# A change to a kernel

A Trainium2 kernel in raw Bass. Each change is traced through the code before it is run; then its result is given, and at the end why.

## The inputs

From the reference program:

~~~python
D_MODEL = 1024
BATCH = 1
SEQ = 512
DEPTH = 1
GLA_HEADS = 4
GLA_DK = D_MODEL // 2 // GLA_HEADS
GLA_DV = D_MODEL // GLA_HEADS
GLA_QK_W = GLA_HEADS * GLA_DK
GLA_V_W = GLA_HEADS * GLA_DV
GLA_GATE_RANK = 16
GLA_GATE_NORMALIZER = 16.0
GLA_LOG_GATE_MIN = -0.5
GLA_CHUNK = 64
SWA_HEADS = 8
SWA_KV_HEADS = 2
SWA_HEAD_DIM = 128
SWA_Q_W = SWA_HEADS * SWA_HEAD_DIM
SWA_KV_W = SWA_KV_HEADS * SWA_HEAD_DIM
SWA_WINDOW = 128
SWA_BLOCK = 128
ROPE_THETA = 10000.0
D_FF = -(-8 * D_MODEL // (3 * 256)) * 256
NORM_EPS = 1e-6
IN_SPLITS = (GLA_QK_W, GLA_QK_W, GLA_V_W, GLA_V_W, GLA_GATE_RANK, GLA_GATE_RANK,
             SWA_Q_W, SWA_KV_W, SWA_KV_W, D_MODEL, D_MODEL)
D_IN = sum(IN_SPLITS)
MEM_LEN = 256
DA_HEADS = 8
DA_HEAD_DIM = 64
DA_QK = DA_HEADS * 2 * DA_HEAD_DIM
DA_V = DA_HEADS * 2 * DA_HEAD_DIM
Q_BLOCK = 128
SSD_EXPAND = 2
SSD_INNER = SSD_EXPAND * D_MODEL
SSD_HEAD_DIM = 64
SSD_HEADS = SSD_INNER // SSD_HEAD_DIM
SSD_GROUPS = 4
SSD_STATE = 128
def setup_inputs(seed=0):
    out = dict(first_inputs(seed))
    for name, value in second_inputs(seed + 1).items():
        if name != "x":
            out[name + "_2"] = value
    return out
def setup_inputs(seed=0):
    import zlib
    import numpy as np
    out = dict(_drawn_inputs(seed))
    spreads = {}
    factors = {'gla_gate_bias_fwd': 8.0,
     'gla_gate_bias_bwd': 8.0,
     'gla_out_norm_g': 5.75,
     'swa_q_norm_g': 8.0,
     'swa_k_norm_g': 8.0,
     'swa_sinks': 8.0,
     'norm_ffn_g': 2.925,
     'ffn1_pre_g_2': 4.055,
     'ffn1_post_g_2': 5.74,
     'mix_pre_g_2': 2.84,
     'mix_post_g_2': 4.493,
     'b_gate_2': 8.0,
     'da_lambda_q1_2': 4.701,
     'da_lambda_k1_2': 8.0,
     'da_subln_g_2': 20.886,
     'ssd_conv_b_2': 4.117,
     'ssd_norm_g_2': 15.7,
     'xa_pre_g_2': 5.467,
     'xa_post_g_2': 25.931,
     'mem_norm_g_2': 3.531,
     'ffn2_pre_g_2': 40.06,
     'ffn2_post_g_2': 200.0,
     'ssd_D_2': 8.0}
    for name, (base, spread) in spreads.items():
        noise = np.random.default_rng([zlib.crc32(name.encode()), seed]).standard_normal(out[name].shape)
        drawn = base * np.exp(spread * noise) if base else spread * noise
        out[name] = __import__('jax').numpy.asarray(drawn.astype(out[name].dtype))
    for name, factor in factors.items():
        out[name] = (out[name] * factor).astype(out[name].dtype)
    return out
~~~

## The kernel

This version passes the check below. Parts that the changes do not touch are left out, as marked.

~~~python
from collections import namedtuple
from contextlib import ExitStack
import numpy as np
import concourse.bass as bass
from concourse import mybir
F32 = mybir.dt.float32
F32R = mybir.dt.float32r
ACT = mybir.ActivationFunctionType
ALU = mybir.AluOpType
AX = mybir.AxisListType.X
P = 128
S = 512
D = 1024
KC = D // P
EPS = 1e-6
SUBLN_EPS = 1e-5
EXP_LN_SET = "natural_log_exp_and_others"
# ... lines 18 to 24 left out
SSD_GROUPS, SSD_HEADS, SSD_P, SSD_STATE = 4, 32, 64, 128
XA_HEADS, XA_HD, MEM = 4, 256, 256
NT = S // P
# ... lines 28 to 31 left out
    cols, at = {}, 0
# ... lines 33 to 42 left out
        cols[name] = (at, n)
# ... lines 44 to 48 left out
def alloc(nc, ctx, c):
    def sb(name, shape, dt=F32):
        return ctx.enter_context(nc.sbuf_tensor(name, shape, dt))
# ... lines 52 to 55 left out
    c.raw = sb("w_raw", [P, 2, KC * P])
    c.w_hi = sb("w_hi", [P, 2, KC * P], F32R)
    c.w_lo = sb("w_lo", [P, 2, KC * P], F32R)
# ... lines 59 to 63 left out
    c.acc = [ctx.enter_context(nc.psum_tensor(f"acc{i}", [P, S], F32)) for i in range(2)]
    c.loaded = [[ctx.enter_context(nc.semaphore(f"w_loaded{i}_{h}")) for h in range(2)] for i in range(2)]
    c.hi_done = ctx.enter_context(nc.semaphore("w_hi_done"))
    c.lo_done = ctx.enter_context(nc.semaphore("w_lo_done"))
    c.used = ctx.enter_context(nc.semaphore("w_used"))
    c.acc_free = [ctx.enter_context(nc.semaphore(f"acc_free{i}")) for i in range(2)]
    c.stages = 0
    c.unit = 0
# ... lines 72 to 80 left out
def unit_halves(chunks):
    half = (chunks + 1) // 2
    return (0, slice(0, half * P)), (1, slice(half * P, chunks * P))
def load_unit(c, sp, slot, chunks, src, free=None, old=KC):
    for h, cols in unit_halves(chunks):
# ... lines 86 to 90 left out
def stream_loads(c, sp, stream, following, after=None):
# ... lines 92 to 106 left out
def split_hi(c, act, i, k, last=False):
# ... lines 108 to 112 left out
    for h, cols in unit_halves(chunks):
        act.wait_ge(c.loaded[k % 2][h], (c.unit // 2 + i * (n // 2) + k // 2 + 2) * 16)
        c.nc.scalar.activation(c.w_hi[:, k % 2, cols], c.raw[:, k % 2, cols], ACT.Copy).then_inc(c.hi_done, 1)
def split_lo(c, dve, i, k, last=False):
# ... lines 117 to 120 left out
    for h, cols in unit_halves(chunks):
# ... lines 122 to 124 left out
def wait_tile(c, eng, i, k):
    eng.wait_ge(c.used, c.unit + i * c.stream.n + k + 1)
def multiply_tile(c, pe, i, k0, t, parts, cols=slice(0, S), norm=None, between=None, keep=False):
# ... lines 128 to 152 left out
def wait_evacuated(c, eng, i, t):
    eng.wait_ge(c.acc_free[t % 2], c.tile // 2 + i * (c.stream.tiles // 2) + t // 2 + 2)
# ... lines 155 to 181 left out
    sem = lambda name: held.enter_context(c.nc.semaphore(tag + name))
# ... lines 183 to 185 left out
        phase = (stream, following, c.unit, c.tile)
        with ExitStack() as own:
            built = build(c, Scope(block, own), phase, *args)
        c.unit, c.tile = phase[2] + stream.rounds * stream.n, phase[3] + stream.rounds * stream.tiles
# ... lines 190 to 193 left out
    c.stream, c.following, c.unit, c.tile = phase
class MemoryNorm:
    def __init__(self, c, ctx, gain, source, hi, lo):
        sb, ps, sem = local(c, ctx)
# ... lines 198 to 200 left out
        self.loaded, self.squared, self.added, self.total, self.log_done, self.rstd_done, self.normed, self.hi_done, self.lo_done = (
            sem("mem_in"), sem("mem_squared"), sem("mem_added"), sem("mem_total"), sem("mem_log"), sem("mem_rstd"),
            sem("mem_normed"), sem("mem_hi"), sem("mem_lo"))
# ... lines 204 to 239 left out
        sem, sb = local(c, ctx)[2], local(c, room)[0]
# ... lines 241 to 243 left out
        self.hi_done, self.lo_done = sem("h_hi"), sem("h_lo")
# ... lines 245 to 283 left out
    def __init__(self, c, ctx, total, firsts, cols, slots, places=None, spots=None):
        sb, ps, sem = local(c, ctx)
        self.spots = spots
        self.c, self.total, self.firsts, self.slots, self.cols = c, total, firsts, slots, cols
# ... lines 288 to 311 left out
        sb, ps, sem = local(c, ctx)
        self.c, self.lam, self.bank = c, sb("lam", [P, LINE]), bank
        self.products, self.summed, self.exped, self.steps = sem("products"), sem("lam_sum"), sem("lam_exp"), sem("lam")
# ... lines 315 to 322 left out
    def exponentials(self, act):
        act.wait_ge(self.summed, 1)
        act.activation(self.lam[:, 4:6], self.bank[:, 0:2], ACT.Exp).then_inc(self.exped, 1)
# ... lines 326 to 333 left out
    phases, unit, tile = [], c.unit, c.tile
    for n, s in enumerate(order):
        phases.append((s, order[n + 1] if n + 1 < len(order) else following, unit, tile))
        unit, tile = unit + s.rounds * s.n, tile + s.rounds * s.tiles
    out_phase, up_phases, down_phase, last_phase = phases[0], phases[1::2], phases[2], phases[4]
    c.unit, c.tile = unit, tile
    sem, sb = local(c, ctx)[2], local(c, room)[0]
    root = LateRoot(c, ctx, room, banks[5])
    t = sb("gate_silu", [P, 2 * S])
    gate, silu = t[:, 0:S], t[:, S:2 * S]
# ... lines 344 to 346 left out
    gate_done, silu_done, up_done, hid_done, hid_hi_done, hid_lo_done = (
        sem("gate"), sem("silu"), sem("up"), sem("hid"), sem("hid_hi"), sem("hid_lo"))
# ... lines 349 to 353 left out
    mean_y, log_y, rooted_y, log_x, rooted_x, t_done, x_done, h_hi_done, h_lo_done, x_squared, x_added, x_squares_used = (
        sem("mean_y"), sem("log_y"), sem("root_y"), sem("log_x"), sem("root_x"), sem("t"), sem("x_halves"),
        sem("h_hi_halves"), sem("h_lo_halves"), sem("x_squared"), sem("x_added"), sem("x_squares_used"))
# ... lines 357 to 371 left out
        cols = HALVES[m]
# ... lines 373 to 415 left out
        for phase in phases:
# ... lines 417 to 444 left out
        for n, (_, cols) in enumerate(LAST):
# ... lines 446 to 493 left out
        for n, (row, cols) in enumerate(LAST):
# ... lines 495 to 556 left out
        for n, (row, cols) in enumerate(LAST):
# ... lines 558 to 584 left out
def front_programs(c, ctx, phase, inputs, gate_inputs, y_hi, y_lo):
    sb, ps, sem = local(c, ctx)
    x_in, small_in, ones_in, ident_in = inputs
    w_lr, up_in, keep_in, masks_in = gate_inputs
    H = GLA_HEADS
    v_tok, scores = sb("v_tok", [P, NT, 2 * P]), sb("scores", [P, NT, P])
    state, q_dec = sb("state", [P, 2, 3, 2 * P]), sb("q_dec", [P, 2, S])
    gate, sq, rstd, y = sb("gate", [P, 2, S]), sb("sq", [P, 2, S]), sb("rstd", [P, S]), sb("y", [P, 2, S])
# ... lines 593 to 601 left out
    X_PARTS = [(0, 1), (1, 2), (2, 4), (4, 6), (6, 8)]
# ... lines 603 to 610 left out
    low_done, lr_done, z_done, clamped, softplus, gated, cum_done = (
        sem("low"), sem("lr"), sem("z"), sem("clamped"), sem("softplus"), sem("gate_scaled"), sem("cum"))
    gate_raw, gate_done = sem("gate_raw"), sem("gate")
# ... lines 614 to 634 left out
    def sync(sp):
        enter(c, phase)
        def load_x(n):
            part = slice(*X_PARTS[n])
# ... lines 639 to 656 left out
    def tensor(pe):
        enter(c, phase)
        raw = [(y_hi, y_lo)]
        h = [(c.h_hi, c.h_lo)]
        def unit(i, u):
            multiply_tile(c, pe, 0, 6 * i + u, 6 * i + u, raw if i == 0 else h,
                          norm=Ready(h_lo_done, 0) if (i, u) == (1, 0) else None)
# ... lines 664 to 680 left out
        def mean_square():
# ... lines 682 to 726 left out
        def outputs(i):
            pe.wait_ge(masked, i + 1)
            pe.wait_ge(states, 6 * i + 6)
            for e in range(2):
                dv = slice(e * P, (e + 1) * P)
                for t in range(NT):
                    at = slice(t * P, (t + 1) * P)
                    inter = ([(0, t - 1)] if t > 0 else []) + ([(1, 2 - t)] if t < 3 else [])
                    pe.matmul(b[e][:, at], v_tok[:, t, dv], scores[:, t, :], start=True, stop=False)
                    for n, (d, s) in enumerate(inter):
                        mm = pe.matmul(b[e][:, at], state[:, d, s, dv], q_dec[:, d, at],
                                       start=False, stop=n == len(inter) - 1)
                mm.then_inc(out_done, 1)
# ... lines 740 to 750 left out
        multiply_tile(c, pe, 0, 1, 1, raw, between=lambda chunk: mean_square() if chunk == 2 else None)
# ... lines 752 to 789 left out
    def scalar(act):
# ... lines 791 to 809 left out
        def h_split(k):
            act.wait_ge(normed_done, k + 1)
            act.activation(c.h_hi[:, k, :], NORMED[k % 4], ACT.Copy).then_inc(h_hi_done, 1)
# ... lines 813 to 818 left out
        def exponentials(i):
            act.wait_ge(cum_done, 2 * (i + 1))
            if i > 0:
                act.wait_ge(states, 6 * i)
            for d in range(2):
                act.activation(decay[:, d, :], cum[:, i % 2, d, :], ACT.Exp).then_inc(exps, 1)
                act.activation(grow[:, d, :], cum[:, i % 2, d, :], ACT.Exp, scale=-1.0).then_inc(exps, 1)
        def value(i, e):
# ... lines 827 to 876 left out
        exponentials(0)
        h_split(3)
        h_split(4)
        split_hi(c, act, 0, 3)
# ... lines 881 to 894 stand in the diff
            wait_tile(c, act, 0, 6 * i)
            act.activation(q[:], c.acc[0][:], ACT.Copy, scale=float(GLA_DK) ** -0.5).then_inc(c.acc_free[0], 1)
            split_hi(c, act, 0, 6 * i)
            exponentials(i)
            wait_tile(c, act, 0, 6 * i + 1)
            act.activation(k_[:], c.acc[1][:], ACT.Copy).then_inc(c.acc_free[1], 1)
# ... lines 901 to 923 left out
    def vector(dve):
# ... lines 925 to 951 left out
        def h_split(k):
            dve.wait_ge(h_hi_done, k + 1)
            dve.tensor_tensor(c.h_lo[:, k, :], NORMED[k % 4], c.h_hi[:, k, :].bitcast(F32),
                              ALU.subtract).then_inc(h_lo_done, 1)
# ... lines 956 to 1103 left out
    last = (lambda pe: output_squares(pe, H - 1), lambda act: y_split_hi(act, H - 1), lambda dve: y_split_lo(dve, H - 1), y_lo_done)
    return Programs(sync, tensor, scalar, vector, None), last
class Attention:
    def __init__(self, c, ctx, keys, maps, dv, scale, bias, turns=2, places=None, banks=None):
        sb, ps, sem = local(c, ctx)
# ... lines 1109 to 1118 left out
            places = ([[sb(f"s{par}_{m}", [P, at * P]) for m in range(maps)] for par in range(2)], sb("pt", [P, at, P]))
        self.s, self.pt = places
        small = lambda name: sb(name, [P, 2, LINE // 2])[:, :, 0:self.n]
        self.ntop, self.den, self.rec = small("ntop"), small("den"), small("rec")
        self.turns = turns
# ... lines 1124 to 1128 left out
        self.turned, self.pt_done, self.outs, self.y_free = (
            sem("turned"), sem("pt"), sem("outs"), sem("y_free"))
# ... lines 1131 to 1161 left out
    def exponentials(self, act, g, par):
        for n in range(NT):
            count = self.keys[n][1] * P
            for m in range(self.maps):
                j = n * self.maps + m
                act.wait_ge(self.read, g * self.n + j + 3)
                s = self.s[par][m][:, self.at[n] * P:self.at[n] * P + count]
                act.activation(s, s, ACT.Exp, bias=self.ntop[:, par, j:j + 1], scale=-1.0,
                               accum_out=self.den[:, par, j:j + 1]).then_inc(self.exped, 1)
# ... lines 1171 to 1180 left out
    def take_transposes(self, act, g):
        act.wait_ge(self.outs, (g + 1) * self.dv)
        for n in range(NT):
            act.wait_ge(self.turned, 2 * NT + g * NT + n + 1)
            count = self.keys[n][1]
            act.activation(self.pt[:, self.at[n]:self.at[n] + count, :], self.turn[n % self.turns][:, 0:count * P],
                           ACT.Copy).then_inc(self.pt_done, 1)
    def outputs(self, pe, g, v_tok):
        pe.wait_ge(self.pt_done, self.turns + (g + 1) * NT)
        pe.wait_ge(self.y_free, (g + 1) * self.dv)
        for e in range(self.dv):
            for n in range(NT):
                first, count = self.keys[n]
                for a in range(count):
                    mm = pe.matmul(self.out[e][:, n * P:(n + 1) * P], v_tok(first + a, e), self.pt[:, self.at[n] + a, :],
                                   start=a == 0, stop=a == count - 1)
            mm.then_inc(self.outs, 1)
class GatedTiles:
    def __init__(self, c, ctx, y, out):
        sb, ps, sem = local(c, ctx)
# ... lines 1201 to 1220 left out
    def sigmoid(self, act, g):
        act.wait_ge(self.args, g + 1)
        act.activation(self.sig[:], self.sig[:], ACT.Exp).then_inc(self.done, 1)
# ... lines 1224 to 1231 left out
def swa_programs(c, ctx, phase, y_hi, y_lo, tables, y_gla, part, linear):
    sb, ps, sem = local(c, ctx)
    bias, cos, sin = sb("bias", [P, 3 * P]), sb("cos", [P, S]), sb("sin", [P, S])
    keys = swa_keys()
    att = Attention(c, ctx, keys, 1, 1, float(SWA_HD) ** -0.5,
                    lambda n: bias[:, (keys[n][0] - n + 1) * P:(keys[n][0] - n + 1 + keys[n][1]) * P])
    gated = GatedTiles(c, ctx, y_gla, part)
# ... lines 1239 to 1241 left out
    v, v_tok, sink_exp = sb("v", [P, S]), sb("v_tok", [P, NT, P]), sb("sink_exp", [P, 2, NT])
# ... lines 1243 to 1245 left out
        sem("tables"), sem("squared"), sem("total"), sem("log"), sem("rstd"), sem("normed"),
        sem("roped"), sem("mixed_free"))
    v_turned, v_done, sink_done, hi_done, chain, sinks_in = (
# ... lines 1249 to 1379 left out
    def vector(dve):
# ... lines 1381 to 1384 left out
        def body(i, last):
# ... lines 1386 to 1403 left out
            def weights(j):
                g, par = SWA_GRP * i + j, j % 2
                dve.wait_ge(att.exped, (g + 1) * NT)
                dve.wait_ge(sink_done, g + 1)
                chained(dve.tensor_tensor(att.den[:, par, :], att.den[:, par, :], sink_exp[:, par, :], ALU.add))
                chained(dve.reciprocal(att.rec[:, par, :], att.den[:, par, :]))
                for q in range(NT):
                    s = att.s[par][0][:, att.at[q] * P:(att.at[q] + keys[q][1]) * P]
                    dve.tensor_scalar(s, s, att.rec[:, par, q:q + 1], None, ALU.mult).then_inc(att.probs, 1)
# ... lines 1413 to 1447 left out
def mix_programs(c, ctx, phase, y, attended, before, out_hi, out_lo):
    sb, ps, sem = local(c, ctx)
    last_head, finish_hi, finish_lo, y_done = attended
    sig, total, term = sb("sig", [P, S]), sb("total", [P, 2, S]), sb("term", [P, S])
    sum_done, hi_done, lo_done = sem("sum"), sem("hi"), sem("lo")
# ... lines 1453 to 1499 left out
GH = SSD_HEADS // SSD_GROUPS
SUM, MINUS_SUM, DT, TO_END, WHOLE = range(5)
class SsdSteps:
    def __init__(self, c, ctx, tok, scratch, keep_in, last_in, banks, root):
        H = SSD_HEADS
        sb, ps, sem = local(c, ctx)
        self.c, self.tok, self.scratch, self.sources, self.root = c, tok, scratch, (keep_in[0:H, :], last_in), root
        self.keep, self.last = sb("keep", [H, S]), sb("last", [P, P])
# ... lines 1508 to 1510 left out
        self.tables_in, self.halved = sem("tables"), sem("projected_halves")
        self.act_done, self.dve_done, self.turn_done, self.tok_done, self.whole_done, self.stored = (
            sem("scalar_steps"), sem("vector_steps"), sem("turned"), sem("by_token"), sem("whole"), sem("stored"))
# ... lines 1514 to 1519 left out
    def store(self, sp):
        sp.wait_ge(self.dve_done, 9)
        sp.dma_start(self.scratch.rearrange("g j h s -> (g j h) s"), self.sums).then_inc(self.stored, 16)
# ... lines 1523 to 1529 left out
    def last_rows(self, pe):
        H = SSD_HEADS
        pe.wait_ge(self.tok_done, 1)
# ... lines 1533 to 1557 stand in the diff
        tok = self.tok
        act.wait_ge(self.dve_done, 10)
        act.activation(tok[:, :, TO_END], tok[:, :, TO_END], ACT.Exp).then_inc(self.tok_done, 1)
# ... lines 1561 to 1604 left out
def branch_programs(c, ctx, stream, following, places, y_hi, y_lo, causal, gain, part, steps, root_x, banks, lam, first_units, x_root):
    phase = (stream, following, c.unit, c.tile)
# ... lines 1607 to 1613 left out
    v_tok = sb("v_tok", [P, 2, NT, P])
# ... lines 1615 to 1618 left out
    gated, normed_done, h_hi_done, h_lo_done = sem("gated"), sem("normed"), sem("h_hi"), sem("h_lo")
    v_turned, squared, total, rstd_done, y_done, hi_done, lo_done, chain, scaled, v_done = (
# ... lines 1621 to 1640 left out
    def tensor(pe):
        enter(c, phase)
        h = [(c.h_hi, c.h_lo)]
        def unit(g, name):
            k = places[name, g]
            multiply_tile(c, pe, 0, k, k, h)
# ... lines 1647 to 1654 left out
        def outputs(g):
            pe.wait_ge(v_done, g + 1)
            att.outputs(pe, g, lambda kt, e: v_tok[:, g % 2, kt, :])
        def mean_square(g):
# ... lines 1659 to 1661 left out
        def value(j):
# ... lines 1663 to 1728 left out
    def scalar(act):
        enter(c, phase)
        def take_v_tok(g):
            act.wait_ge(v_turned, g + 1)
            act.activation(v_tok[:, g % 2], mixed[:], ACT.Copy).then_inc(mixed_free, 1)
            act.wait_ge(mixed_free, 2 * g + 1)
            act.sem_inc(v_done, 1)
        def square(g):
            act.wait_ge(att.outs, g + 2)
# ... lines 1738 to 1743 left out
        def y_split(g):
            act.wait_ge(y_done, g + 1)
# ... lines 1746 to 1759 stand in the diff
        att.start_act(act)
        for g in range(H):
            weights_hi(g, "q")
# ... lines 1763 to 1770 left out
            weights_hi(g, "k")
            if g > 0:
                square(g - 1)
            att.exponentials(act, g, g % 2)
            weights_hi(g, "v")
# ... lines 1776 to 1782 stand in the diff
                    weights_hi(n, "dt")
        att.take_transposes(act, H - 1)
# ... lines 1785 to 1796 stand in the diff
    def vector(dve):
        enter(c, phase)
        def take(g, name, to):
            k = places[name, g]
            wait_tile(c, dve, 0, k)
            dve.tensor_tensor(to, c.acc[k % 2][:], root_x[:], ALU.mult).then_inc(c.acc_free[k % 2], 1)
        def normalize(k):
            if k >= 4:
                dve.wait_ge(h_lo_done, k - 3)
            dve.scalar_tensor_tensor(normed[k % 4], c.x[:, k, :], vec(c, gain, k), root_x[:], ALU.mult, ALU.mult).then_inc(normed_done, 1)
        def low(k):
            dve.wait_ge(h_hi_done, k + 1)
            dve.tensor_tensor(c.h_lo[:, k, :], normed[k % 4], c.h_hi[:, k, :].bitcast(F32), ALU.subtract).then_inc(h_lo_done, 1)
# ... lines 1810 to 1812 left out
        def weights(g):
            par = g % 2
            dve.wait_ge(att.exped, (g + 1) * att.n)
            dve.reciprocal(att.rec[:, par, :], att.den[:, par, :]).then_inc(chain, 1)
            dve.wait_ge(chain, 2 * g + 1)
            second = att.rec[:, par, :].rearrange("p (n m) -> p n m", m=2)[:, :, 1]
            dve.tensor_scalar(minus[:], second, lam.lam[:, 7:8], None, ALU.mult).then_inc(chain, 1)
            dve.wait_ge(chain, 2 * g + 2)
            for n in range(NT):
                at = slice(att.at[n] * P, (att.at[n] + n + 1) * P)
                s2 = att.s[par][1][:, at]
                dve.tensor_scalar(s2, s2, minus[:, n:n + 1], None, ALU.mult).then_inc(scaled, 1)
            if g < H - 1:
                take_gate(g)
            for n in range(NT):
                at = slice(att.at[n] * P, (att.at[n] + n + 1) * P)
                s1, s2 = (att.s[par][m][:, at] for m in range(2))
                dve.wait_ge(scaled, NT * g + n + 1)
                dve.scalar_tensor_tensor(s1, s1, att.rec[:, par, 2 * n:2 * n + 1], s2,
                                         ALU.mult, ALU.add).then_inc(att.probs, 1)
# ... lines 1833 to 1840 left out
        def y_split(g):
# ... lines 1842 to 1851 left out
        for g in range(H):
# ... lines 1853 to 1875 left out
            if g == STEPS_BEHIND:
                for n in range(2):
                    k = places["dt", n]
                    wait_tile(c, dve, 0, k)
                    steps.take_half(dve, n, c.acc[k % 2]).then_inc(c.acc_free[k % 2], 1)
# ... lines 1881 to 1891 left out
                take_gate(g)
# ... lines 1893 to 1899 stand in the diff
            if 2 <= j < 6:
                normalize(2 * j - 4)
# ... lines 1902 to 1907 stand in the diff
    root_x = sb("root_x", [P, S])
# ... lines 1909 to 1960 left out
PLACES = {"y_ssd_lo": HID + 2560, "y_ssd_early": EARLY_AT, "heads_hi": HID, "heads_lo": HID + 16384, "keys": HID + 32768, "v_tok": HID + 40960,
# ... lines 1962 to 1968 stand in the diff
    xs, zs = sb("xs", [P, 2, S]), sb("z_silu", [P, 2, S])
# ... lines 1970 to 2014 left out
    def tensor(pe):
        enter(c, phase)
        def unit(name, i, between=None):
            k = places[name, i]
            multiply_tile(c, pe, 0, k, k, [(c.h_hi, c.h_lo)], between=between)
# ... lines 2020 to 2047 left out
        def outputs(p):
            pe.wait_ge(states, 5 * (p + 1))
            if p > 0:
                pe.wait_ge(moved_done, p)
                pe.wait_ge(skip_done, p)
            for t in range(1, NT):
                mm = pe.matmul(po[:, at(t)], state[:, t - 1, :], c_[:, at(t)], start=True, stop=True)
            mm.then_inc(off_done, 1)
            pe.wait_ge(weighed, p + 1)
            for h in range(2):
                for t in range(NT):
                    mm = pe.matmul(pd[64 * h:64 * h + 64, at(t)], xdt[:, t, SSD_P * h:SSD_P * (h + 1)],
                                   m[:, h, at(t)], start=True, stop=True)
            mm.then_inc(diag_done, 1)
        def mean_square(i):
# ... lines 2063 to 2066 left out
        def between(behind):
            def steps(chunk):
                for step, n in behind.get(chunk, ()):
                    step(n)
            return steps
        for i in range(G):
# ... lines 2073 to 2083 left out
            unit("z1", i, between({5: [(mean_square, i - 1), (outputs, p)] if i > 0 else [(outputs, p)]}))
            for j in range(2, GP):
                unit(f"x{j}", i, between({0: [(turn_x, p + j - 1)], 6: [(make_states, p + j - 1)]}))
                unit(f"z{j}", i, between({5: [(outputs, p + j - 1)]}))
        p = GP * G
# ... lines 2089 to 2095 stand in the diff
        enter(c, phase)
        def take(name, i):
# ... lines 2098 to 2101 left out
            act.activation(u[:, n % 2, 3:3 + S], c.acc[k % 2][:], ACT.Copy).then_inc(taken, 1)
            act.activation(conv[:, n % 2, :], c.acc[k % 2][:], ACT.Identity, scale=small("ssd_conv_w_2", 24 * i + 18 + n),
                           bias=small("ssd_conv_b_2", 6 * i + n)).then_inc(c.acc_free[k % 2], 1)
# ... lines 2105 to 2138 left out
        def square(p):
# ... lines 2140 to 2142 left out
            if j == 0:
                if i > 0:
                    act.wait_ge(total, i)
                act.activation(squares[:], y_out[:, p, :], ACT.Square).then_inc(summed, 1)
            else:
                act.activation(sq[:], y_out[:, p, :], ACT.Square).then_inc(squared, 1)
# ... lines 2149 to 2155 left out
        def gate(g):
            k = places["gate", g]
# ... lines 2158 to 2163 stand in the diff
            act.preload_act_table(ACT.Silu)
            silu("b", i)
# ... lines 2166 to 2168 left out
            act.activation(b_tok[:], pb[:], ACT.Copy).then_inc(b_tok_done, 1)
# ... lines 2170 to 2197 left out
    def vector(dve):
# ... lines 2199 to 2275 left out
        def normed_output(i):
            dve.wait_ge(rstd_done, i + 1)
            for p in range(GP * i, GP * (i + 1)):
# ... lines 2279 to 2284 stand in the diff
            p = GP * i
            convolve("b", i)
# ... lines 2287 to 2333 left out
def values_programs(c, ctx, phase, y, split, scanned, gates, part, memory):
# ... lines 2335 to 2340 left out
    hi_done, lo_done, sum_done = sem("y_hi"), sem("y_lo"), sem("sum")
# ... lines 2342 to 2417 left out
def tail_programs(c, held, streams, places, parts, at, mem_h, y, gains, out, valued):
# ... lines 2419 to 2427 left out
    with ExitStack() as own:
# ... lines 2429 to 2431 left out
        root_y, root_x, t = sb("root_y", [P, S]), sb("root_x", [P, S]), sb("t", [P, 2 * S])
        gate, silu, up, hid = sb("gate", [P, S]), sb("silu", [P, S]), sb("up", [P, S]), sb("hid", [P, S])
        zero, total_x = sb("zero", [P, MEM]), sb("ssq_x", [P, S])
        heads_hi, heads_lo, keys, v_tok, q, s0, s1, pt = at
        att = Attention(c, ctx, [(0, 2)] * NT, 1, 2, float(XA_HD) ** -0.5, lambda n: zero[:], turns=1, places=([[s0], [s1]], pt))
        v_bank = ps("v_bank")
        att.turn, att.turns = [att.turn[0], v_bank], 2
        full = slice(0, S)
# ... lines 2440 to 2446 stand in the diff
        mean_y, log_y, rooted_y, mean_x, log_x, rooted_x = (
            sem("mean_y"), sem("log_y"), sem("root_y"), sem("mean_x"), sem("log_x"), sem("root_x"))
# ... lines 2449 to 2455 stand in the diff
        assert all(places["v", r, 0] % 2 == 0 for r in range(2))
# ... lines 2457 to 2466 left out
        def part(dve, n, j):
# ... lines 2468 to 2518 left out
        def mean_of_x(pe):
# ... lines 2520 to 2539 left out
        def tensor(pe):
# ... lines 2541 to 2544 left out
            def unit(u, sources, behind={}, **kw):
                def between(chunk):
                    for step, *n in behind.get(chunk, ()):
                        step(*n)
                k = places[u]
                multiply_tile(c, pe, 0, k, k, sources, between=between, **kw)
            def memory(n, g, e, behind={}):
                unit((n, g, e), mem, behind, cols=slice(0, MEM))
            def values(r, n):
# ... lines 2554 to 2558 left out
                for a in range(4):
                    j, kt = (a % 2, a // 2) if by_tile else divmod(a, 2)
# ... lines 2561 to 2567 left out
                    if chunk == KC - 1:
                        mm.then_inc(c.used if kt == 1 else v_raw, 1)
                if not by_tile:
# ... lines 2571 to 2577 stand in the diff
            def turns(g, *blocks):
                pe.wait_ge(v_done, XA_HEADS)
# ... lines 2580 to 2586 stand in the diff
            memory("k", 0, 0)
            memory("k", 0, 1)
# ... lines 2589 to 2595 left out
                if m == 0:
                    mean_of_y(pe, 0, KC)
# ... lines 2598 to 2604 stand in the diff
                        behind[1] = [(outputs, g - 2)]
                    unit(("q", g, 0), h, behind)
                    unit(("q", g, 1), h, {5: [(turns, g - 1, 0, 1)], 7: [(turns, g - 1, 2, 3)]})
            last = XA_HEADS - 1
            def xo_chunks(n, chunks):
# ... lines 2610 to 2613 left out
                for j in chunks:
                    pe.wait_ge(att.y_free, 2 + j + 1)
# ... lines 2616 to 2664 left out
            for m in range(2):
                for n in range(2):
                    k = 6 + 2 * m + n
                    multiply_tile(c, pe, 0, k * per, k, sources, HALVES[m],
                                  between=lambda chunk: mean_of_y(pe, 3, 28) if (m, n, chunk) == (1, 0, 7) else None)
            mean_of_y(pe, 4, 30)
        def scalar(act):
# ... lines 2672 to 2682 left out
            def take_values(r, kt):
                act.activation(v_tok[:, 2 * r:2 * r + 2, kt, :], c.acc[kt][:].rearrange("p (g f) -> p g f", g=2),
                               ACT.Copy).then_inc(c.acc_free[kt], 2)
                wait_evacuated(c, act, 0, places["v", r, 2 + kt])
                act.sem_inc(v_done, 1)
            def take_heads(g):
                for e in range(2):
                    act.wait_ge(att.outs, 2 + 2 * g + e + 1)
                    act.activation(heads_hi[:, 2 * g + e, :], att.out[e][:], ACT.Copy).then_inc(hi_done, 1)
            def split_merged(n):
                act.wait_ge(merged_done, n + 1)
                act.activation(heads_hi[:, n, :], y[:, n, :], ACT.Copy).then_inc(merged_hi, 1)
            def weights(u):
                split_hi(c, act, 0, places[u])
            def steps(n, first, end):
                for j in range(first, end):
# ... lines 2699 to 2711 stand in the diff
            att.start_act(act)
            for n in range(KC):
                k = places["mo", n]
                weights(("mo", n))
# ... lines 2716 to 2724 left out
                    if FIRST_NORM.index(("add", j)) // 2 + 2 == m:
                        steps(0, j, j + 1)
# ... lines 2727 to 2741 stand in the diff
            take_heads(last - 1)
            att.take_transposes(act, last)
# ... lines 2744 to 2748 left out
            def take_y(k, row, cols):
                wait_tile(c, act, 0, k)
                act.activation(y[:, row, cols], c.acc[k % 2][:, cols], ACT.Copy).then_inc(c.acc_free[k % 2], 1)
# ... lines 2752 to 2793 left out
        def vector(dve):
            def merged_low(n):
                dve.wait_ge(merged_hi, n + 1)
                dve.tensor_tensor(heads_lo[:, n, :], y[:, n, :], heads_hi[:, n, :].bitcast(F32),
                                  ALU.subtract).then_inc(merged_lo[n % 2], 1)
            def weights(u):
                split_lo(c, dve, 0, places[u])
# ... lines 2801 to 2808 stand in the diff
                dve.reciprocal(att.rec[:, g % 2, :], att.den[:, g % 2, :]).then_inc(chain, 1)
# ... lines 2810 to 2813 left out
            def heads_low(g):
                for e in range(2):
                    dve.wait_ge(hi_done, 2 * g + e + 1)
                    dve.tensor_tensor(heads_lo[:, 2 * g + e, :], att.out[e][:], heads_hi[:, 2 * g + e, :].bitcast(F32),
                                      ALU.subtract).then_inc(att.y_free, 1)
            def take_y(k, row, cols):
                wait_tile(c, dve, 0, k)
                dve.tensor_copy(y[:, row, cols], c.acc[k % 2][:, cols]).then_inc(c.acc_free[k % 2], 1)
# ... lines 2822 to 2835 left out
                    take_lo(dve, 0, j)
            enter(c, cross)
# ... lines 2838 to 2847 stand in the diff
                take_y(places["mo", n], n, full)
                if n == KC - 1:
                    y_sq.gather(dve, n)
                weights(("mo", n))
            order = MEMORY_UNITS
            for m, u in enumerate(order):
                weights(u)
                for step, j in FIRST_NORM[2 * m - 2:2 * m] if m > 0 else ():
                    beside(step, j)
            for step, j in FIRST_NORM[2 * len(order) - 2:]:
# ... lines 2858 to 2864 stand in the diff
                    att.maxima(dve, g - 1, (g - 1) % 2)
                take_q(g, 0)
                weights(("q", g, 0))
# ... lines 2868 to 2924 left out
            for n in range(10):
# ... lines 2926 to 2931 left out
                dve.tensor_copy(y[:, row, cols], c.acc[n % 2][:, cols]).then_inc(c.acc_free[n % 2], 1)
# ... lines 2933 to 2935 left out
                if n == 8:
# ... lines 2937 to 2946 stand in the diff
                y_sq.gather(pool, n)
# ... lines 2948 to 2986 left out
def build_program(nc, a, out):
# ... lines 2988 to 3008 left out
    units, scan_places = scan_units(a)
    s_ssd = Stream(1, units, len(units))
    s_sout = Stream(1, [(KC, lambda i, g=g, u=u: a["w_ssd_out"][g, u]) for g in range(KC) for u in (1, 2)], KC)
# ... lines 3012 to 3016 left out
    def pair(ctx, name, chunks, cols=S):
        return (ctx.enter_context(nc.sbuf_tensor(name + "_hi", [P, chunks, cols], F32R)),
                ctx.enter_context(nc.sbuf_tensor(name + "_lo", [P, chunks, cols], F32R)))
    def buf(ctx, name, shape):
        return ctx.enter_context(nc.sbuf_tensor(name, shape, F32))
    def placed(name, shape, dt):
        return nc.alloc_sbuf_tensor_at(name, shape, dt, offset=PLACES[name])
    scratch = nc.dram_tensor("ssd_sums", (SSD_GROUPS, GH // 2, 2, S), F32).ap()
    c.fwd_mask = a["masks"][:, 0]
    with ExitStack() as ctx:
        alloc(nc, ctx, c)
        with ExitStack() as mix:
# ... lines 3029 to 3034 left out
            y_swa, part = pair(mix, "y_swa", KC), buf(mix, "part_gla", [P, KC, S])
# ... lines 3036 to 3039 left out
        part = buf(part_place, "part_attn", [P, KC, S])
        with ExitStack() as mix:
            tok = buf(mix, "tok", [P, SSD_GROUPS, 5, NT, GH])
            with ExitStack() as g:
                first.close()
                middle_block(c, g, front, swa, mix_, merged, merged_done, (s_out, (s_gu1, s_gu2), (s_dn1, s_dn2)), s_da, s_ssd,
                             ("norm_ffn_g", "ffn1_pre_g_2", "ffn1_post_g_2", "mix_pre_g_2"), DOWN, part, branch_places,
                             a["causal"], (tok, scratch, a["keep"], a["last"]))
            block.close()
            last = ctx.enter_context(ExitStack())
# ... lines 3050 to 3056 stand in the diff
            at = [placed(n, shape, dt) for n, shape, dt in (
                ("heads_hi", [P, KC, S], F32R), ("heads_lo", [P, KC, S], F32R), ("keys", [P, XA_HEADS, 2, MEM], F32),
                ("v_tok", [P, XA_HEADS, 2, 2 * P], F32), ("q", [P, 2, 2, S], F32),
                ("s0", [P, NT * 2 * P], F32), ("s1", [P, NT * 2 * P], F32), ("pt", [P, NT * 2, P], F32))]
# ... lines 3061 to 3157 left out
~~~

## The check

Each version is built for the chip and then run in the instruction-level simulator with its race detector on. The run must end, and the outputs must be finite and agree with the reference within bounds. A version can fail by a data race, a semaphore race, a deadlock, NaN or inf, wrong values, a read of memory that it has not written, or a refusal by the build. The simulator fills memory that was never written with NaN and refuses most reads of bytes that still belong to an earlier tile.

## Change 1, to the kernel above

~~~diff
--- before.py
+++ after.py
@@ -881,14 +881,13 @@
         h_split(5)
         h_split(6)
         split_hi(c, act, 0, 4)
-        act.wait_ge(gate_raw, 1)
-        act.activation(gate[:, 0, :], gate[:, 0, :], ACT.Silu).then_inc(gate_done, 1)
-        h_split(7)
         key_tokens(0)
         value_tokens(0)
+        h_split(7)
         split_hi(c, act, 0, 5)
-        act.wait_ge(gate_raw, 2)
-        act.activation(gate[:, 1, :], gate[:, 1, :], ACT.Silu).then_inc(gate_done, 1)
+        for e in range(2):
+            act.wait_ge(gate_raw, e + 1)
+            act.activation(gate[:, e, :], gate[:, e, :], ACT.Silu).then_inc(gate_done, 1)
         act.preload_act_table_set(EXP_LN_SET)
         soft_gate(1)
         for i in range(1, H):
@@ -1533,25 +1532,24 @@
         pe.wait_ge(self.tables_in, 32)
         pe.matmul(self.whole[:, 0:NT * H], self.last[:], self.by_tok[:], start=True, stop=True).then_inc(self.whole_done, 1)
     def exponentials(self, act):
-        act.preload_act_table_set(EXP_LN_SET)
         act.activation(self.a_neg[:], vec(self.c, "ssd_A_log_2", parts=SSD_HEADS), ACT.Exp).then_inc(self.act_done, 1)
         act.wait_ge(self.dve_done, 1)
         act.activation(self.e, self.x, ACT.Abs).then_inc(self.act_done, 1)
         act.wait_ge(self.act_done, 2)
         act.activation(self.e, self.e, ACT.Exp, scale=-1.0).then_inc(self.act_done, 1)
     def logarithm(self, act):
-        act.preload_act_table_set(EXP_LN_SET)
         act.wait_ge(self.dve_done, 2)
         act.activation(self.v, self.u, ACT.Ln).then_inc(self.act_done, 1)
     def tables(self, act):
         tok, H = self.tok, SSD_HEADS
-        act.preload_act_table_set(EXP_LN_SET)
         act.wait_ge(self.turn_done, 2)
         act.activation(self.by_tok[:], self.turned[0][:, 0:NT * H], ACT.Copy).then_inc(self.tok_done, 1)
         act.wait_ge(self.tok_done, 1)
         act.activation(tok[:, :, SUM], self.grouped(self.by_tok[:]), ACT.Copy).then_inc(self.tok_done, 1)
         act.activation(tok[:, :, MINUS_SUM], self.grouped(self.by_tok[:]), ACT.Copy, scale=-1.0).then_inc(self.tok_done, 1)
         act.activation(tok[:, :, DT], self.grouped(self.turned[1][:, 0:NT * H]), ACT.Copy).then_inc(self.tok_done, 1)
+    def whole_table(self, act):
+        tok, H = self.tok, SSD_HEADS
         act.wait_ge(self.whole_done, 1)
         act.activation(tok[:, :, WHOLE], self.grouped(self.whole[:, 0:NT * H]), ACT.Exp).then_inc(self.tok_done, 1)
     def end_table(self, act):
@@ -1746,14 +1744,12 @@
             act.activation(y_hi[:, g, :], y[:], ACT.Copy).then_inc(hi_done, 1)
         def weights_hi(g, name):
             split_hi(c, act, 0, places[name, g])
-        def gate(g):
+        def sigmoid(g):
             k = places["gate", g]
-            weights_hi(g, "gate")
             act.preload_act_table(ACT.Sigmoid)
             bias = c.small[:, SMALL["b_gate_2"][0] + g:SMALL["b_gate_2"][0] + g + 1]
             wait_evacuated(c, act, 0, k)
             act.activation(part[:, g, :], part[:, g, :], ACT.Sigmoid, bias=bias).then_inc(gated, 1)
-            act.preload_act_table_set(EXP_LN_SET)
         def high(k):
             act.wait_ge(normed_done, k + 1)
             act.activation(c.h_hi[:, k, :], normed[k % 4], ACT.Copy).then_inc(h_hi_done, 1)
@@ -1776,7 +1772,10 @@
             if g > 0:
                 roots(g - 1)
                 y_split(g - 1)
-            gate(g)
+            weights_hi(g, "gate")
+            if g < H - 1:
+                sigmoid(g)
+                act.preload_act_table_set(EXP_LN_SET)
             take_v_tok(g)
             if g == STEPS_BEHIND:
                 for n in range(2):
@@ -1785,12 +1784,15 @@
         square(H - 1)
         roots(H - 1)
         y_split(H - 1)
+        steps.tables(act)
         for j in range(KC):
-            weights_hi(j, "value")
+            if j < KC - 1:
+                weights_hi(j, "value")
             if j == 0:
-                steps.tables(act)
+                steps.whole_table(act)
             if j == 2:
                 steps.end_table(act)
+                sigmoid(H - 1)
             if 2 <= j < 6:
                 high(2 * j - 4)
                 high(2 * j - 3)
@@ -1893,7 +1895,7 @@
         normed_output(H - 1)
         y_split(H - 1)
         dve.wait_ge(att.turned, (2 + H - 1) * NT)
-        for j in range(KC):
+        for j in range(KC - 1):
             product(j)
             if j == 1:
                 steps.to_end(dve)
@@ -1902,6 +1904,7 @@
                 normalize(2 * j - 3)
                 low(2 * j - 4)
                 low(2 * j - 3)
+        dve.wait_ge(gated, KC)
     return Programs(sync, tensor, scalar, vector, gpsimd)
 def middle_block(c, ctx, front, swa, mix, merged, merged_done, streams, s_branch, following, gains, parts, part, places, causal, steps):
     sb, ps, sem = local(c, ctx)
@@ -1962,7 +1965,7 @@
           "q": HID + 53248, "s0": HID + 61440, "s1": HID + 65536, "mem_h_hi": HID + 69632, "mem_h_lo": HID + 77824,
           "pt": HID + 86016}
 @programs
-def scan_programs(c, ctx, phase, places, tok, scratch, y_out, gates, y_split):
+def scan_programs(c, ctx, phase, places, tok, scratch, part, y_out, gates, y_split):
     sb, ps, sem = local(c, ctx)
     GP, G = GH // 2, SSD_GROUPS
     u, conv = sb("conv_in", [P, 2, LINE + S]), sb("conv", [P, 2, S])
@@ -2089,7 +2092,7 @@
         unit("gate", 0, between({0: [(turn_x, p - 1)], 6: [(make_states, p - 1)]}))
         unit("gate", 1, between({5: [(outputs, p - 1)]}))
         unit("gate", 2)
-        unit("gate", 3, between({2: [(mean_square, G - 1)]}))
+        unit("gate", 3, between({5: [(mean_square, G - 1)]}))
         for g in range(4, KC):
             unit("gate", g)
     def scalar(act):
@@ -2158,6 +2161,10 @@
             split_hi(c, act, 0, k)
             bias = c.small[:, SMALL["b_gate_2"][0] + KC + g:SMALL["b_gate_2"][0] + KC + g + 1]
             act.activation(gates[:, g, :], c.acc[k % 2][:], ACT.Sigmoid, bias=bias).then_inc(c.acc_free[k % 2], 1)
+        act.wait_ge(c.used, c.unit)
+        for h, cols in unit_halves(KC):
+            act.wait_ge(c.loaded[1][h], (c.unit // 2 + 1) * 16)
+            act.activation(c.w_hi[:, 1, cols], c.raw[:, 1, cols], ACT.Copy).then_inc(c.hi_done, 1)
         act.wait_ge(padded, 1)
         for i in range(G):
             take("b", i)
@@ -2279,6 +2286,12 @@
                 dve.scalar_tensor_tensor(y_out[:, p, :], y_out[:, p, :], small("ssd_norm_g_2", p), rstd[:],
                                          ALU.mult, ALU.mult).then_inc(y_out_done, 1)
         dve.memset(u[:, :, 0:3], 0.0).then_inc(padded, 1)
+        dve.wait_ge(c.used, c.unit)
+        dve.tensor_tensor(part[:, KC - 1, :], part[:, KC - 1, :], c.acc[1][:], ALU.mult).then_inc(c.acc_free[1], 1)
+        for h, cols in unit_halves(KC):
+            dve.wait_ge(c.hi_done, 2 * (c.unit + 1) + 1 + h)
+            dve.tensor_tensor(c.w_lo[:, 1, cols], c.raw[:, 1, cols], c.w_hi[:, 1, cols].bitcast(F32),
+                              ALU.subtract).then_inc(c.lo_done, 1)
         dve.wait_ge(padded, 1)
         dve.wait_ge(mask_in, 16)
         for i in range(G):
@@ -2440,7 +2453,7 @@
         y_cols = [full] * 8 + [full] * 4 + [HALVES[0]] * 4 + [HALVES[1]] * 4 + [full] * 6 + [HALVES[0]] * 2 + [HALVES[1]] * 2
         y_sq = Squares(c, ctx, c.ssq, (0, 8, 20), y_cols, [2] * len(y_cols))
         x_sq = Squares(c, ctx, total_x, (0,), [full] * 8, [8] * 8,
-                       spots=[s[:, k * S:(k + 1) * S] for s in (s0, s1) for k in range(2)] + [q[:, 0, e, :] for e in range(2)])
+                       spots=[s[:, k * S:(k + 1) * S] for s in (s0, s1) for k in range(2)] + [q[:, 1, e, :] for e in range(2)])
         x_squared, x_squares_used = sem("x_squared"), sem("x_squares_used")
         zeroed, merged_hi, merged_lo = sem("zeroed"), sem("merged_hi"), [sem("merged_lo_even"), sem("merged_lo_odd")]
         v_raw, v_done, hi_done, chain = sem("v_raw"), sem("v_tok"), sem("y_hi"), sem("vector_chain")
@@ -2449,7 +2462,7 @@
         t_done, x_done, h_hi_done, h_lo_done = sem("t"), [sem("x_even"), sem("x_odd")], sem("h_hi"), sem("h_lo")
         gate_done, silu_done, up_done, hid_done, hid_hi_done, hid_lo_done = (
             sem("gate"), sem("silu"), sem("up"), sem("hid"), sem("hid_hi"), sem("hid_lo"))
-        stored = sem("stored")
+        stored, q_rooted = sem("stored"), sem("q_rooted")
         sources = [(hid_hi[:, a:b, :], hid_lo[:, a:b, :]) for a, b in parts]
         heads = (heads_hi, heads_lo)
         XO0, XO_A, XO_B = places["xo", 0], places["xo", 4, 0], places["xo", 4, 1]
@@ -2571,7 +2584,9 @@
                     mm.then_inc(c.used, 1)
             def scores(g, *blocks):
                 for n in blocks:
-                    if n == 0:
+                    if n == 0 and g == 0:
+                        pe.wait_ge(q_rooted, 2)
+                    elif n == 0:
                         for e in range(2):
                             wait_evacuated(c, pe, 0, places["q", g, e])
                     att.score_tile(pe, g, n, lambda m: [(q[:, g % 2, e, :], keys[:, g, e, :]) for e in range(2)])
@@ -2580,7 +2595,12 @@
                 for n in blocks:
                     att.transpose_tile(pe, g, g % 2, n)
             def outputs(g):
-                att.outputs(pe, g, lambda kt, e: v_tok[:, g, kt, e * P:(e + 1) * P])
+                pe.wait_ge(att.pt_done, att.turns + (g + 1) * NT)
+                pe.wait_ge(att.y_free, (g + 1) * 2)
+                for e in range(2):
+                    for a in range(2):
+                        mm = pe.matmul(att.out[e][:], v_tok[:, g, a, e * P:(e + 1) * P], pt[:, a::2, :], start=a == 0, stop=a == 1)
+                    mm.then_inc(att.outs, 1)
             enter(c, cross)
             att.start_pe(pe)
             pe.wait_ge(mem_done, 2)
@@ -2598,7 +2618,7 @@
             for g in range(XA_HEADS):
                 if g == 0:
                     unit(("q", 0, 0), h, norm=Ready(h_lo_done, 0))
-                    unit(("q", 0, 1), h, {1: [(mean_of_x, pe)]})
+                    unit(("q", 0, 1), h, {5: [(mean_of_x, pe)]})
                 else:
                     behind = {3: [(scores, g - 1, 0, 1)], 7: [(scores, g - 1, 2, 3)]}
                     if g > 1:
@@ -2699,13 +2719,12 @@
                     take_hi(act, n, j)
                     square_x(act, n, j)
             enter(c, cross)
-            act.preload_act_table_set(EXP_LN_SET)
             act.wait_ge(c.used, c.unit)
-            for n in range(4):
+            for n in range(3):
                 split_merged(n)
             take(("k", 0, 0))
             weights(("k", 0, 0))
-            for n in range(4, KC):
+            for n in range(3, KC):
                 split_merged(n)
             take(("k", 0, 1))
             weights(("k", 0, 1))
@@ -2727,15 +2746,18 @@
             for j in range(KC):
                 if FIRST_NORM.index(("add", j)) // 2 + 2 >= len(order):
                     steps(0, j, j + 1)
+            for e in range(2):
+                k = places["q", 0, e]
+                wait_tile(c, act, 0, k)
+                act.activation(q[:, 0, e, :], c.acc[k % 2][:], ACT.Copy).then_inc(c.acc_free[k % 2], 1)
+                weights(("q", 0, e))
             root_of_x(act, 0)
-            for g in range(XA_HEADS):
+            for g in range(1, XA_HEADS):
                 if g > 1:
                     take_heads(g - 2)
-                if g > 0:
-                    att.exponentials(act, g - 1, (g - 1) % 2)
+                att.exponentials(act, g - 1, (g - 1) % 2)
                 weights(("q", g, 0))
-                if g > 0:
-                    att.take_transposes(act, g - 1)
+                att.take_transposes(act, g - 1)
                 weights(("q", g, 1))
             last = XA_HEADS - 1
             att.exponentials(act, last, last % 2)
@@ -2801,8 +2823,6 @@
             def take_q(g, e):
                 k = places["q", g, e]
                 wait_tile(c, dve, 0, k)
-                if g == 0 and e == 0:
-                    dve.wait_ge(rooted_x, 1)
                 dve.tensor_tensor(q[:, g % 2, e, :], c.acc[k % 2][:], root_x[:], ALU.mult).then_inc(c.acc_free[k % 2], 1)
             def probabilities(g):
                 dve.wait_ge(att.exped, (g + 1) * NT)
@@ -2838,10 +2858,10 @@
             att.start_dve(dve)
             dve.memset(zero[:], 0.0).then_inc(zeroed, 1)
             dve.wait_ge(zeroed, 1)
-            for n in (0, 2):
+            for n in range(3):
                 merged_low(n)
             weights(("k", 0, 0))
-            for n in (4, 6):
+            for n in range(3, KC):
                 merged_low(n)
             weights(("k", 0, 1))
             for n in range(KC):
@@ -2858,7 +2878,13 @@
                 beside(step, j)
             for j in range(1, KC):
                 x_sq.gather(dve, j)
-            for g in range(XA_HEADS):
+            for e in range(2):
+                weights(("q", 0, e))
+            dve.wait_ge(rooted_x, 1)
+            for e in range(2):
+                wait_evacuated(c, dve, 0, places["q", 0, e])
+                dve.tensor_tensor(q[:, 0, e, :], q[:, 0, e, :], root_x[:], ALU.mult).then_inc(q_rooted, 1)
+            for g in range(1, XA_HEADS):
                 if g > 1:
                     heads_low(g - 2)
                 if g > 0:
@@ -2937,10 +2963,6 @@
                     steps(3, 6, KC + 2)
             steps(4, 0, KC + 2)
         def gpsimd(pool):
-            for n in range(1, KC, 2):
-                pool.wait_ge(merged_hi, n + 1)
-                pool.tensor_tensor(heads_lo[:, n, :], y[:, n, :], heads_hi[:, n, :].bitcast(F32),
-                                   ALU.subtract).then_inc(merged_lo[n % 2], 1)
             for n in range(KC - 1):
                 y_sq.gather(pool, n)
             for n in range(8, 15):
@@ -3050,7 +3072,7 @@
             with ExitStack() as ssd:
                 y_ssd, gates = buf(ssd, "y_ssd", [P, 2 * KC, S]), buf(ssd, "gates", [P, KC, S])
                 y_split = (placed("y_ssd_lo", [P, 2 * KC, S], F32R), placed("y_ssd_early", [P, EARLY, S], F32R))
-                scan, scanned = scan_programs(c, last, s_ssd, s_sout, scan_places, tok, scratch, y_ssd, gates, y_split)
+                scan, scanned = scan_programs(c, last, s_ssd, s_sout, scan_places, tok, scratch, part, y_ssd, gates, y_split)
                 mem_h = [placed(n, [P, KC, MEM], F32R) for n in ("mem_h_hi", "mem_h_lo")]
                 values, valued = values_programs(c, last, s_sout, s_cross, y_ssd, y_split, scanned, gates, part, ("mem_norm_g_2", a["mem"], *mem_h))
         with part_place:
~~~

### Trace

1. The hunks in order.
 - Front `scalar`: both `Silu` calls go after `key_tokens(0)`, `value_tokens(0)`, `h_split(7)` and `split_hi(…, 5)`. Touches `gate`, `gate_raw`, `gate_done`.
 - `SsdSteps`: three table preloads go. `tables` is cut in two, the second part being `whole_table`, which waits `whole_done`.
 - Branch `gate` becomes `sigmoid`; head 7's call moves to `j == 2` of the value loop. `steps.tables` moves ahead of that loop.
 - The last `weights_hi(7, "value")` and `product(7)` leave the branch; DVE ends it on `gated >= KC`.
 - Scan: takes `part`; `mean_square` moves to chunk 5; ACT and DVE take over the split of scan unit 1 and the last product (`acc[1]`, `w_hi`/`w_lo` slot 1).
 - Tail: square spots move to `q[:, 1]`. New `q_rooted`. `outputs` uses 512-column matmuls. `mean_of_x` goes to chunk 5.
 - Tail: ACT copies raw q of head 0 and DVE scales it in place. GpSimd's `merged_low` work moves to DVE.

2. Front. Does delaying the gate `Silu` lose an order? Each call still waits `gate_raw >= e + 1` and increments `gate_done` once, so after both calls the counts are 2 and 2. `h_split(7)` waits `normed_done >= 8`, and DVE's `norm(7)` presumably needs earlier `h_lo_done`. The bodies of `key_tokens` and `value_tokens`, and the DVE and PE order around them, are left out. No printed line makes either wait on `h_hi_done` 8 or on `gate_done`. Nothing printed forms a cycle.

3. `SsdSteps`. Tok counts: `by_tok` gives `tok_done` 1, then SUM 2, MINUS_SUM 3, DT 4, WHOLE 5, TO_END 6, the same sequence as before. `last_rows` waits `tok_done >= 1`, given now before the value loop, so `whole_done` follows and `whole_table` sits at `j == 0` as before. `tables` needs only `turn_done >= 2`. It now stands ahead of `weights_hi(0, "value")`, whose split feeds the second unit after value 0. PE's place for the turns is left out. A turn placed after value unit 2 would hang; no printed line puts it there.

4. Tables of functions. The Trainium skill's ScalarE page says a function missing from the active set gives wrong results, but a back-end pass normally places a load before every activation that needs one. The removed preloads of `SsdSteps` are also redundant on the printed path: `sigmoid(g)` for g below 7 is followed by `preload_act_table_set(EXP_LN_SET)`, and head 7's `Sigmoid` comes after `end_table`'s `Exp`. Later work in that loop (`high`) is `Copy`. This closes.

5. Head 7's sigmoid. It reads `part[:, 7]` after `wait_evacuated(c, act, 0, k)`, so DVE's write of it, scaled by `root_x`, is complete. `gated` reaches 8 at `j == 2`. Could `product(j)` for small j wait for all eight? Its body is left out. If it waited `gated >= 8` at j = 0, acc[0] would not be freed and value unit 2 could not run. A wait of `j + 1` needs only 7 by j = 6, which the first seven heads give. The new trailing `dve.wait_ge(gated, KC)` is what orders product 7 after the sigmoid.

6. Last product in scan. `dve.wait_ge(c.used, c.unit)`: `c.unit` in the scan equals the branch's start plus its unit count, so all branch matmuls are complete. The last unit has odd k when the count is even, so its bank is `acc[1]`. The product reads `part[:, 7]` in SBUF and one PSUM operand, which is legal on VectorE. `acc_free[1]` rises by one, which PE's scan unit 1 must see before it writes `acc[1]`.

7. Split of scan unit 1. The old call, with branch base b and last k = n-1, waited `(b//2 + (n-1)//2 + 2) * 16`. With n and b even that is `((b+n)//2 + 1) * 16`, equal to the new `(c.unit // 2 + 1) * 16`. The DVE wait is `2 * (c.unit + 1) + 1 + h`: two increments per unit, with units 0 to c.unit complete, giving first and second half of unit c.unit+1. This agrees. `w_hi` slot 1 was last read by branch unit n-1, and `act.wait_ge(c.used, c.unit)` covers it. `w_lo` is covered by the same wait on DVE.

8. Can the branch's SP loads wait for the delayed `lo_done`? `stream_loads` is left out. Unit k+2 shares a raw slot with unit k and needs unit k's splits only. Under that scheme the last branch load is scan unit 1, which needs the split of branch unit n-1, complete earlier. Scan unit 3's load belongs to the scan. No cycle is printed.

9. `padded` order: DVE issues the memset, then the product and the lows; ACT does the hi split before waiting `padded`. ACT's split needs nothing from scan DVE, and the DVE lows need only ACT's hi. It closes. `part` is kept alive by `part_place`; the later reader in values comes after scan tile 1, whose PE write waited `acc_free[1]`, so the RAW has a semaphore path.

10. Tail, GpSimd removal. `merged_low(n)` now runs on DVE for n = 0..7, each after `merged_hi >= n + 1`, and increments `merged_lo[n % 2]`: four each, as before. ACT splits 0, 1, 2, then does `take(k,0,0)`, its weights, then 3..7; DVE follows the same order. PE's memory units do not read `heads`, so the early k take cannot be blocked by the later merges.

11. Raw q of head 0. ACT: `wait_tile`, copy to `q[:, 0, e, :]`, `acc_free` +1, `weights`. DVE: `weights(("q", 0, e))` comes without its own `wait_tile`. Is `w_lo` overwritten under PE? `split_lo` subtracts `w_hi`, which ACT writes only after `wait_tile`; the scan's explicit form of the same work shows it gated on `hi_done`. That orders it.

12. Scaling. DVE waits `rooted_x >= 1`, then `wait_evacuated` for tile q(0,e), which is reached by ACT's increment. It rewrites `q[:, 0, e]` in place elementwise and increments `q_rooted`. PE's scores(0) waits `q_rooted >= 2`. For g = 2, `take_q` overwrites `q[:, 0]` after `maxima` of earlier scores. Scores of head 0 are issued inside unit q(1,0), which DVE waits for by `wait_tile`, though blocks 2 and 3 come after the unit's last matmul. Deadlock? PE's `mean_of_x` at chunk 5 of q(0,1) needs ACT's squares and DVE's gathers of x, all ahead of ACT's copies of q and of DVE's new loop; ACT's copy of q(0,1) precedes `root_of_x`, and that needs only unit q(0,1), inside which the mean is issued. No cycle.

13. Spots. Squares of x now lie in `q[:, 1]`; the old `q[:, 0]` would clash with raw q. First overwrite is `take_q(1, 0)`, after `rooted_x`, which follows the whole sum. Each half has 512 columns, as `S`.

14. `outputs`. `pt` has 8 blocks; block index is 2n + a, since `keys` is `(0, 2)` four times. `pt[:, a::2, :]` takes 0,2,4,6 or 1,3,5,7: 4 × 128 = 512 columns, n-major, matching `att.out[e][:]` of one bank. `start` at a = 0 clears the bank's `has_written` bits and overwrites, and a = 1 adds, so the group is complete. `pt_done` and `y_free` waits are the old ones with dv = 2. The moving operand has three dimensions against a 2-D output; the element counts agree, and the Trainium skill's limit of 512 moving columns holds.

15. Weighing. No printed line fails. Residual risks are orders in left-out bodies: `product`'s wait on `gated`, PE's place for the step turns, and `key_tokens` against `h_split(7)`; each would be a deadlock. The riskiest new access is DVE's product on `part[:, 7]` and `acc[1]` across the phase edge, closed by `dve.wait_ge(gated, KC)` and `dve.wait_ge(c.used, c.unit)`. The forecast is a pass.

Verdict before the run: it passes the check (chance of passing: 79 in 100).

### Result

The version passed the check. It also gave the right result on a Trainium2 chip.

## Why change 1 passed

A near version failed with a data race:

~~~text
RaceCondition: Single-core race (core 0)
READ(q_11381) without proper synchronization with prior op WRITE(q_11381) which is Activation instruction #1673, but this READ is only synchronized with Activation instructions through #1671.
Prior Instruction I-17696 : ACT Activation wait:S[w_used]>=355 out=[dt.float32@q_11381_set:[[2048, 128], [1, 512]]] in=[dt.float32@acc0_set:[[512, 128], [1, 512]], 0, 1, 0] func=ActivationFunctionType.Copy  update:S[acc_free0]++1
[cut]
~~~

From that version to this one:

~~~diff
--- before.py
+++ after.py
@@ -2454,5 +2454,5 @@
         y_sq = Squares(c, ctx, c.ssq, (0, 8, 20), y_cols, [2] * len(y_cols))
         x_sq = Squares(c, ctx, total_x, (0,), [full] * 8, [8] * 8,
-                       spots=[s[:, k * S:(k + 1) * S] for s in (s0, s1) for k in range(2)] + [q[:, 0, e, :] for e in range(2)])
+                       spots=[s[:, k * S:(k + 1) * S] for s in (s0, s1) for k in range(2)] + [q[:, 1, e, :] for e in range(2)])
         x_squared, x_squares_used = sem("x_squared"), sem("x_squares_used")
         zeroed, merged_hi, merged_lo = sem("zeroed"), sem("merged_hi"), [sem("merged_lo_even"), sem("merged_lo_odd")]
~~~

The place most easily broken is `q[:, 0, e, :]`. ACT now copies raw head 0 queries there before `root_of_x(act, 0)`, while `x_sq` keeps two of its six square spots in `q`. ACT's copy waits only `c.used` through `wait_tile(c, act, 0, k)`. For `e = 0` that orders it after PE's unit, not after DVE's handling of the squares. Before the change DVE wrote `q[:, 0]` only after `rooted_x`, hence after the whole sum, so spots there were safe.

The line that keeps it right is `[q[:, 1, e, :] for e in range(2)]`. Its first overwrite is `take_q(1, 0)`, which DVE issues after its `dve.wait_ge(rooted_x, 1)`.

The near version differs only in that line and keeps `q[:, 0, e, :]`. Its message names an ACT `Copy` from `acc0` into `q_11381`, waiting `w_used>=355`, and a READ synchronized with Activation only through #1671 while the copy is #1673. The reader is cut off. It is likely a gather of a square from the shared spot, since the moved spots are the only difference.

The trace in hindsight. The forecast was right. Step 13 decided it, with "the old `q[:, 0]` would clash with raw q".

Step 12 says "Scores of head 0 are issued inside unit q(1,0), which DVE waits for by `wait_tile`". The printed `behind = {3: [(scores, g - 1, 0, 1)], 7: [(scores, g - 1, 2, 3)]}` does place them there.
That wait orders PE's reads only as far as the unit's last matmul; blocks 2 and 3 are issued after it, and `maxima`'s waits on `scored` order those.



Steps 2, 3, 5, 8 and 10 rested on left-out bodies. The pass settles the simulator's view of step 15's doubts: `product`'s wait on `gated`, the place of the turns, and `key_tokens` against `h_split(7)`. The chip run gave the right result too.

To carry over. When an engine begins writing a buffer earlier than before, check every temporary that borrows those bytes, and find the wait that orders its last reader before the new write.
